# A change to a kernel

A Trainium2 kernel in Tile. Each change is traced through the code before it is run; then its result is given, and at the end why.

## The inputs

From the reference program:

~~~python
D_MODEL = 1024
BATCH = 1
SEQ = 512
DEPTH = 2
CHUNK = 64
N_META = 16
N_HEADS_A = 8
HEAD_DIM = 64
D_A = N_HEADS_A * HEAD_DIM
N_IDX_HEADS = 8
IDX_DIM = HEAD_DIM
TOPK_MAX = 256
POOL_WINDOWS = (2, 4, 8, 16)
N_POOL_GROUPS = len(POOL_WINDOWS)
D_B = D_MODEL // 2
POOL_GROUP_DIM = D_B // N_POOL_GROUPS
Q_BLOCK = 128
ROPE_THETA = 10000.0
EPS = 1e-6
NEG_INF = -1e30
IN_WIDTHS = (D_A, HEAD_DIM, HEAD_DIM, D_A, D_B, D_B, N_IDX_HEADS * IDX_DIM, IDX_DIM, N_IDX_HEADS, 2 * D_MODEL)
D_IN = sum(IN_WIDTHS)
kernel_name = 'hybrid_dsa_pool_gated_block'
_drawn_inputs = setup_inputs
def setup_inputs(seed: int = 0) -> dict:
    key = jax.random.key(seed)
    ks = jax.random.split(key, 12)
    def nrm(k, shape, scale):
        return scale * jax.random.normal(k, shape, jnp.float32)
    return {
        'x': nrm(ks[0], (BATCH, SEQ, D_MODEL), 1.0),
        'meta_tokens': nrm(ks[1], (N_META, D_MODEL), 1.0),
        'norm_gain': 1.0 + nrm(ks[2], (DEPTH, D_MODEL), 0.05),
        'w_in': nrm(ks[3], (DEPTH, D_MODEL, D_IN), D_MODEL ** -0.5),
        'q_norm_gain': 1.0 + nrm(ks[4], (DEPTH, HEAD_DIM), 0.05),
        'k_norm_gain': 1.0 + nrm(ks[5], (DEPTH, HEAD_DIM), 0.05),
        'pool_w': nrm(ks[6], (DEPTH, N_POOL_GROUPS, POOL_GROUP_DIM, POOL_GROUP_DIM), POOL_GROUP_DIM ** -0.5),
        'pool_b': nrm(ks[7], (DEPTH, D_B), 0.02),
        'pool_scale': 1.0 + nrm(ks[8], (DEPTH, D_B), 0.1),
        'w_branch_a': nrm(ks[9], (DEPTH, D_A, D_MODEL), D_A ** -0.5),
        'w_branch_b': nrm(ks[10], (DEPTH, D_B, D_MODEL), D_B ** -0.5),
        'w_out': nrm(ks[11], (DEPTH, D_MODEL, D_MODEL), D_MODEL ** -0.5),
    }
def setup_inputs(seed=0):
    import zlib
    import numpy as np
    out = dict(_drawn_inputs(seed))
    spreads = {}
    factors = {'q_norm_gain': 8.0, 'k_norm_gain': 8.0, 'pool_b': 6.016}
    for name, (base, spread) in spreads.items():
        noise = np.random.default_rng([zlib.crc32(name.encode()), seed]).standard_normal(out[name].shape)
        drawn = base * np.exp(spread * noise) if base else spread * noise
        out[name] = jnp.asarray(drawn.astype(out[name].dtype))
    for name, factor in factors.items():
        out[name] = (out[name] * factor).astype(out[name].dtype)
    return out
~~~

## The kernel

This version passes the check below. Parts that the changes do not touch are left out, as marked.

~~~python
from collections import deque
from contextlib import ExitStack, nullcontext
import concourse.bass as bass
import concourse.tile as tile
from concourse import mybir
from concourse._compat import with_exitstack
F32 = mybir.dt.float32
F32R = mybir.dt.float32r
AF = mybir.ActivationFunctionType
OP = mybir.AluOpType
AX = mybir.AxisListType
D = 1024
KT = D // 128
T = 528
NM = 16
NH = 8
HD = 64
EPS = 1e-6
BIG = 1e30
TAKEN = -3e38
IDX_SCALE = (NH ** -0.5) * (HD ** -0.5)
TOK = [(0, 16), (16, 128), (144, 128), (272, 128), (400, 128)]
HB = 272
NCOL = 968
LB = 6
# ... lines 26 to 35 left out
R_IDX = 3
UF = 2
QI = 3
LEAD = 5
NK = [144, 272, 400, 528]
KPARTS = [[(0, 144)], [(0, 272)], [(0, 400)], [(0, 272), (272, 256)]]
KV = 200
class Metered:
    def __init__(self, engine, cost):
        self.engine, self.cost, self.us = engine, cost, 0.0
    def __getattr__(self, name):
        fn = getattr(self.engine, name)
        def call(*a, **k):
# ... lines 49 to 54 stand in the diff
        n *= d
    return n
def pe_cost(name, out, a, b):
    if name == "transpose":
        return 0.082 if a.dtype == F32R else 0.107
    n = cols(b)
    if a.dtype == F32R:
        return max(n / 2167, 0.107)
    return 4 * n / 2400 / (2 if out.shape[0] <= 64 else 1)
def dve_cost(name, out, a=None, *rest):
    if name == "memset":
        return 0.1
    n = max(cols(out), cols(a))
    return 0.15 + n * (0.00052 if name in ("tensor_copy", "tensor_scalar") else 0.00104)
# ... lines 69 to 75 stand in the diff
    tmp = ctx.enter_context(tc.tile_pool(name="tmp", bufs=2))
    psum = ctx.enter_context(tc.tile_pool(name="psum", bufs=4, space=bass.MemoryType.PSUM))
    ctx.enter_context(tc.manual_schedule(engines={mybir.EngineType.PE, mybir.EngineType.DVE}))
    def f(ap):
        return ap.bitcast(F32)
    BANKS = {"d": 3, "a": 4, "v": 1}
    def bank(tag, dt=F32):
        return psum.tile([128, 512], dt, tag=tag, name=tag, bufs=BANKS[tag])
    def w_rows(w, c0, cols):
        return w.rearrange("(k p) e -> p k e", p=128)[:, :, c0:c0 + cols]
    chunks = []
    mixed, by_dma, plain, keep = set(), set(), set(), set()
    metas = {7: 0, 10: 1}
    for l in range(2):
        wi = w_rows(w_in[l], 0, w_in.shape[2])
        keep |= {len(chunks), len(chunks) + 2}
        chunks.append([(wi[:, :, 2176:2432], 0)])
        plain.add(len(chunks))
        chunks.append([(wi[:, :, 512:640], 0), (wi[:, :, 2688:2816], 128)])
# ... lines 95 to 105 left out
    def w_place():
        c = W["load"]
        W["load"] += 1
        kt = chunks[c][0][0].shape[1]
        raws[c] = [wpool.tile([128, kt // 2, 2048 // kt], F32, tag="raw", name="raw", bufs=4) for s in range(2)]
        return c
    def w_fetch(c, s):
        kt = chunks[c][0][0].shape[1]
        for src, o in chunks[c]:
            nc.sync.dma_start(raws[c][s][:, :, o:o + src.shape[2]], src[:, s * kt // 2:(s + 1) * kt // 2, :])
# ... lines 116 to 128 left out
        return wpool.tile([128, 1024], F32R, tag="w", name="w", bufs=8)
    def w_prep_enqueue(casts_first=False, after=None):
# ... lines 131 to 134 left out
        kt = chunks[c][0][0].shape[1]
        cols = 2048 // kt
# ... lines 137 to 142 left out
        parts = ready[c] = ([], [])
        def split(which):
            t = w_tile().rearrange("p (k e) -> p k e", e=cols)
            parts[which].extend(t[:, k] for k in range(kt // 2))
            return t
        his = {}
        def high(s):
            his[s] = split(0)
            act.copy(his[s], raws[c][s])
        def low(s):
            dve.tensor_sub(split(1), raws[c][s], f(his[s]))
# ... lines 154 to 156 left out
        def second():
            low(0)
            high(1)
        def minus(s):
            t = split(1)
            act.activation(t, raws[c][s], AF.Copy, scale=-1.0)
            gp.dma_start(t, raws[c][s], accum_op=OP.add)
        def plus(s):
            t = split(0)
            act.copy(t, raws[c][s])
# ... lines 167 to 169 left out
        def highs():
            with tc.issue_after(after[0]) if after else nullcontext():
# ... lines 172 to 175 left out
        elif c in by_dma:
            prep_q.extend((lambda: minus(0), lambda: minus(1), lambda: plus(0)))
            if c in metas:
                prep_q.append(lambda: meta_queries(metas[c], raws[c]))
            prep_q.append(lambda: plus(1))
        else:
            prep_q.extend((lambda: high(0), second, lambda: low(1)))
    def mixed_prep(c):
# ... lines 184 to 187 left out
        def hi(n):
            t = w_tile().rearrange("p (s k e) -> p s k e", s=2, k=4)
            ops[n] = t
            act.copy(t[:, 0], blk[src[n]])
        def lo(n):
            dve.tensor_sub(ops[n][:, 1], blk[src[n]], f(ops[n][:, 0]))
        def mix(eng, to, x, y, op):
            eng.tensor_tensor(blk[to], blk[x], blk[y], op=op)
# ... lines 196 to 201 left out
        def i2():
# ... lines 203 to 206 left out
            mix(dve, "a21", "a21", "a22", OP.add)
# ... lines 208 to 226 left out
        def counted(fn):
            def item():
                fn()
# ... lines 230 to 232 left out
        return [counted(fn) for fn in (i0, i1, i2, i3, i4, i5, i6, i7, i8)]
# ... lines 234 to 236 left out
    def chunk(ahead=True):
# ... lines 238 to 240 left out
        if ahead:
            w_prep_enqueue()
# ... lines 243 to 247 left out
    def later(fn, n=2):
        pend.append((count[0] + n, fn))
# ... lines 250 to 265 left out
    def group_done():
        count[0] += 1
        due = [p for p in pend if p[0] <= count[0]]
        for p in due:
            pend.remove(p)
        for p in due:
            p[1]()
        if prep_q and hold[0]:
            hold[0] -= 1
            prep_one()
        half_done()
        spare[0] += FULL * (pe.us - seen[0]) - (dve.us - seen[1])
        spare[0] = min(spare[0], CAP)
        seen[0], seen[1] = pe.us, dve.us
        while spare[0] > 0 and sel:
            before = dve.us
            try:
                next(sel[0])
            except StopIteration:
                sel.popleft()
            spare[0] -= dve.us - before
        seen[1] = dve.us
# ... lines 288 to 295 left out
    start = one.tile([128, 2, D], F32, tag="D", name="start")
    junk, mt = start[:, 0, :], start[:16, 1, :]
    dma = nc.sync.dma_start
    xt = one.tile([128, 4, D], F32, tag="C", name="xt")
    dma(consts[:, :128], c_tab[:, :128])
    dma(xt[:, 0, :D // 2], x[0, 0:128, :D // 2])
# ... lines 302 to 315 left out
        ps = bank("d")
# ... lines 317 to 322 left out
    dma(xt[:, 0, D // 2:], x[0, 0:128, D // 2:])
# ... lines 324 to 331 left out
    ident = consts[:, 0:128]
# ... lines 333 to 339 left out
    act.copy(identr, ident)
    mhalf = one.tile([128, 1], F32, name="mhalf")
    dve.memset(mhalf, -0.5)
    parT = one.tile([128, 32], F32, name="parT")
    rowed = one.tile([128, 6, 5], F32, name="rowed")
    rk0, rstd, ss0, e0, hr, ir = (rowed[:, i] for i in range(6))
    fold = one.tile([128, 32], F32, name="fold")
    psc = one.tile([128, 8], F32, name="psc")
    RES = [one.tile([128, KT, T], F32, tag="R", name="res")]
    dram = ctx.enter_context(tc.tile_pool(name="dram", bufs=1, space=bass.MemoryType.DRAM))
    KK = one.tile([128, 2, T], F32R, name="KK")
# ... lines 351 to 362 left out
        return tmp.tile([128, n], F32, tag=f"sm{n}", name=name, bufs=6)
    def sheet(n, name):
        if n > HB:
            return tmp.tile([128, 544], F32, tag="L", name=name, bufs=LB)
        return tmp.tile([128, HB], F32, tag="tt", name=name, bufs=6)
    def tables(l, keys):
        if keys:
            gk = tmp.tile([128, 64], F32, tag="gk", name="gk", bufs=1)
            gp.tensor_scalar(gk, gains[:, 1, l], -0.125, None, op0=OP.mult)
# ... lines 372 to 377 left out
        gp.tensor_tensor(Cg, ctab, bc(g), op=OP.mult)
        gp.tensor_tensor(Sg.rearrange("p t (a d) -> p t a d", a=2), s4, sw(g), op=OP.mult)
    def inv_rms(o, i, eng=gp):
        half = mhalf[:o.shape[0], :1].to_broadcast(list(o.shape))
        if i is not None:
            eng.tensor_scalar(o, i, EPS, None, op0=OP.add)
        return gp.tensor_tensor(o, o, half, op=OP.pow).ins
    hhi = one.tile([128, KT, T], F32R, name="hhi")
    hlo = one.tile([128, KT, T], F32R, name="hlo")
    H = hhi, hlo
    NF = [None]
    NM = []
    def norm_cols(l, rstd, tiles):
        a, b = TOK[tiles[0]][0], sum(TOK[tiles[-1]])
        rb = bank("a")
        for t in tiles:
            s, m = TOK[t]
            pe.transpose(rb[:, s - a:s - a + m], rstd[:m, t:t + 1].to_broadcast([m, 128]), ident[:m, :m])
        if a == 0:
            NF[0] = [one.tile([128, 4, T], F32, tag=tag, name="nf") for tag in ("Ahi", "Alo")]
        def column(k):
# ... lines 399 to 407 stand in the diff
                column(k)
                end = act.copy(hhi[:, k, a:a + n], nf[k])
            if k >= lag:
                j = k - lag
                (gp if j in pool else dve).tensor_sub(hlo[:, j, a:a + n], nf[j], f(hhi[:, j, a:a + n]))
        return end.ins
    def by_columns(ps, n, passes):
        for p, (h, w) in enumerate(passes):
            for k in range(KT):
# ... lines 417 to 430 stand in the diff
        dst = qm[:, 4 * g:4 * g + 4, :]
        later(lambda: meta_sum(ps, 256, lambda total: q_post(0, total, True, dst, g)), 1)
    def tok_group(t, w):
        e = 256
        s, m = TOK[t]
        ps = bank("d")
        for h in H:
            for k in range(KT):
                pe.matmul(ps[:m, :e], h[:, k, s:s + m], w[0][k][:, :e], start=k == 0 and h is hhi, stop=False)
                if h is hlo and k == 3:
                    half_done()
        for k in range(KT):
            pe.matmul(ps[:m, :e], hhi[:, k, s:s + m], w[1][k][:, :e], start=False, stop=k == KT - 1)
        return ps
    def plain_mm(ps, t, k, raw):
        s, m = TOK[t]
        pe.matmul(ps[:m, :KV], NF[0][k // 4][:, k % 4, s:s + m], raw[k // 4][:, k % 4, :KV], start=k == 0,
                  stop=k == KT - 1)
    def plain_trio(raw, mid):
        pss = [bank("v"), bank("d"), bank("d")]
        for k in range(KT):
# ... lines 452 to 454 left out
        by_columns(pss[0], KV, [(lambda k: NF[0][k // 4][:, k % 4, 0:32], lambda k: raw[k // 4][:, k % 4, :KV])])
        return pss
    def plain_group(t, raw):
        ps = bank("d")
        for k in range(KT):
# ... lines 460 to 463 left out
    def dense(w, mt_, a, n, rhs=H, kt=KT, late=False):
        ps = bank("d")
        c = slice(mt_ * 128, (mt_ + 1) * 128)
        steps = [(w[0], r, k) for k in range(kt) for r in rhs] + [(w[1], rhs[0], k) for k in range(kt)]
        if late:
            steps.sort(key=lambda e: e[2] == kt - 1 if late == "k" else e[1] is rhs[1])
        parts = max(n * kt // 1024, 1)
        for e, (ww, r, k) in enumerate(steps):
            pe.matmul(ps[:, :n], ww[k][:, c], r[:, k, a:a + n], start=e == 0, stop=e == len(steps) - 1)
            if (e + 1) % (len(steps) // parts) == 0 and e + 1 < len(steps):
                (group_done if (e + 1) * 4 // len(steps) == 2 and parts == 4 else half_done)()
        return ps
# ... lines 476 to 482 stand in the diff
        ss = small(1, "ss")
        act.activation(sq[:m], ps[:m, 0:64], AF.Square, scale=HD ** -0.5, accum_out=ss[:m])
        if l == 0:
            act.activation(ss[:m], ss[:m], AF.Relu, bias=e0[:m, t:t + 1])
            gp.tensor_tensor(rk0[:m, t:t + 1], ss[:m], mhalf[:m], op=OP.pow)
            half, raised, plain_ = hr[:m, t:t + 1], ir[:m, t:t + 1], rstd[:m, t:t + 1]
        else:
            rk = small(1, "rk")
            inv_rms(rk[:m], ss[:m])
            half, raised, plain_ = 0.5, IDX_SCALE, 1.0
        t1 = tmp.tile([128, HB], F32, tag="tt", name="t1", bufs=6)
        t2 = tmp.tile([128, HB], F32, tag="tt", name="t2", bufs=6)
        v1 = t1[:m, :128].rearrange("p (g d) -> p g d", g=2)
        for g, (C, S) in enumerate(((Cg, Sg), (ctab, stab))):
            dve.tensor_tensor(v1[:, g], p2[:, g], C[:m, t], op=OP.mult)
            dve.tensor_tensor(t2[:m, 64 * g:64 * g + 64].rearrange("p (a d) -> p a d", a=2),
                              p2[:, g].rearrange("p (a d) -> p a d", a=2)[:, ::-1, :],
                              S[:m, t].rearrange("p (a d) -> p a d", a=2), op=OP.mult)
        if t:
# ... lines 502 to 508 stand in the diff
        else:
            act.activation(VM, ps[:m, 64:128], AF.Copy, scale=half)
            def meta_values():
                rp = bank("a")
                pe.matmul(rp[:, :64], repl, VM, start=True, stop=True)
                for h in range(NH):
                    dve.tensor_scalar(BV[:, h // 2, h % 2, :], rp[:, :64], hmask[:, h:h + 1], None, op0=OP.mult)
            later(meta_values, 3)
        gp.tensor_tensor(t1[:m, :128], t1[:m, :128], t2[:m, :128], op=OP.add)
        ks = tmp.tile([128, 4, 128], F32R, tag="P", name="ks", bufs=PB)
        k4 = ks[:m].rearrange("p (g a) (b d) -> p g a b d", g=2, b=2)
        b1 = v1[:, :, None, :].to_broadcast([m, 2, 2, 64])
        def second():
            if l == 0:
                dve.tensor_tensor(v1, v1, rowed[:m, 0:2, t:t + 1].to_broadcast([m, 2, 64]), op=OP.mult)
            else:
                dve.tensor_scalar(t1[:m, :64], t1[:m, :64], rk[:m], None, op0=OP.mult)
            act.copy(k4[:, :, 0], b1)
        def third():
            dve.tensor_sub(k4[:, :, 1], b1, f(k4[:, :, 0]))
        def trans():
            tp = bank("a", F32R)
            for j in range(4):
                pe.transpose(tp[:, j * 128:j * 128 + m], ks[:m, j, :], identr[:m, :m])
# ... lines 533 to 541 stand in the diff
        t1 = tmp.tile([128, HB], F32, tag="tt", name="t1", bufs=6)
        t2 = tmp.tile([128, HB], F32, tag="tt", name="t2", bufs=6)
        v1 = t1[:m, :256].rearrange("p (h d) -> p h d", h=4)
        C, S = (Cg[:m, t], Sg[:m, t]) if normed else (ctab[:m, t], stab[:m, t])
        dve.tensor_tensor(v1, p3, C[:, None, :].to_broadcast([m, 4, 64]), op=OP.mult)
        dve.tensor_tensor(t2[:m, :256].rearrange("p (h a d) -> p h a d", h=4, a=2), swapped(ps[:m, :256], 4),
                          S.rearrange("p (a d) -> p a d", a=2)[:, None, :, :].to_broadcast([m, 4, 2, 32]), op=OP.mult)
        if normed:
            sq = tmp.tile([128, HB], F32, tag="tt", name="sq", bufs=6)
            act.activation(sq[:m, :256], ps[:m, :256], AF.Square, scale=HD ** -0.5)
            ss = small(4, "ss4")
            rq = small(4, "rq")
        def norms():
            dve.tensor_reduce(ss[:m], sq[:m, :256].rearrange("p (h d) -> p h d", h=4), axis=AX.X, op=OP.add)
            inv_rms(rq[:m] if t == 0 else RQ[:, t - 1, 4 * g:4 * g + 4], ss[:m], dve)
        if normed and t == 0:
            norms()
        gp.tensor_tensor(t1[:m, :256], t1[:m, :256], t2[:m, :256], op=OP.add)
# ... lines 560 to 563 left out
        def second():
            if normed and t == 0:
                dve.tensor_tensor(v1, v1, rq[:m, :, None].to_broadcast([m, 4, 64]), op=OP.mult)
            act.copy(qs[:m, :, 0:64], v1)
            if normed and t:
                norms()
        def third():
            dve.tensor_sub(qs[:m, :, 64:128], v1, f(qs[:m, :, 0:64]))
        def trans():
            tp = bank("a", F32R)
            for h in range(4):
                pe.transpose(tp[:, h * 128:h * 128 + m], qs[:m, h, :], identr[:m, :m])
            act.copy(dst, f(tp).rearrange("p (h c) -> p h c", h=4)[:, :, :m])
        later(second, 1)
        later(third, QN if normed else QI)
        later(trans, QN + 1 if normed else QI + 1)
    SC = {}
    def index_steps(i, g, qS):
        n = NK[i]
        for hh in range(4):
            h = 4 * g + hh
            r = tmp.tile([128, 544], F32, tag="L", name="r", bufs=LB)
            for o, w in KPARTS[i]:
# ... lines 587 to 590 left out
                act.activation(r[:, o:o + e], ps[:, :e], AF.Relu, scale=wab[:, i - 1, h:h + 1])
            later(lambda h=h, r=r: accumulate(i, h, r), 1)
            yield
    def accumulate(i, h, r):
        n = NK[i]
        if h == 0:
            SC[i] = tmp.tile([128, n], F32, tag=f"sc{i}", name=f"sc{i}", bufs=1)
            dve.tensor_scalar(SC[i], r[:, :n], wsg[:, i - 1, 0:1], 0.0, op0=OP.mult, op1=OP.add)
        else:
            dve.scalar_tensor_tensor(SC[i], r[:, :n], wsg[:, i - 1, h:h + 1], SC[i], op0=OP.mult, op1=OP.add)
        if h == NH - 1:
            dve.memset(SC[i][0:64, n - 64:n], -BIG)
            if i % 2:
                sel.append(topk_steps([i - 1, i]))
    X0 = {name: one.tile([128, n], F32, name=f"late_{name}") for name, n in (("w", NH), ("abs", 4), ("sign", 4))}
    def late_weights():
        wp = bank("a")
        w4 = X0["w"].rearrange("p (g a b) -> p a g b", g=2, a=2)
        for a in range(2):
            pe.matmul(wp[64 * a:64 * a + 64, :4].rearrange("p (g b) -> p g b", g=2), ident[:, 64:128], w4[:, a],
                      start=True, stop=True)
        act.activation(X0["abs"], wp[:, :4], AF.Abs, scale=IDX_SCALE)
        act.activation(X0["sign"], wp[:, :4], AF.Sign, scale=-1.0)
    def late_queries(g, raw, now):
        ps = bank("d")
        for k in range(KT):
            for a in range(2):
                pe.matmul(ps[64 * a:64 * a + 64, :128], NF[0][k // 4][:, k % 4, 80:144],
                          raw[k // 4][:, k % 4, 128 * a:128 * a + 128], start=k == 0, stop=k == KT - 1,
                          skip_group_check=True)
        def post():
            p3 = ps[:, :128].rearrange("p (h d) -> p h d", h=2)
            t1 = tmp.tile([128, HB], F32, tag="tt", name="t1", bufs=6)
            t2 = tmp.tile([128, HB], F32, tag="tt", name="t2", bufs=6)
            v1 = t1[:, :128].rearrange("p (h d) -> p h d", h=2)
            dve.tensor_tensor(v1, p3, ctab0[:, None, :].to_broadcast([128, 2, 64]), op=OP.mult)
            dve.tensor_tensor(t2[:, :128].rearrange("p (h a d) -> p h a d", h=2, a=2), swapped(ps[:, :128], 2),
                              stab0.rearrange("p (a d) -> p a d", a=2)[:, None, :, :].to_broadcast([128, 2, 2, 32]),
                              op=OP.mult)
            gp.tensor_tensor(t1[:, :128], t1[:, :128], t2[:, :128], op=OP.add)
            qs = tmp.tile([128, 2, 128], F32R, tag="P", name="qs", bufs=PB)
            dst = tmp.tile([128, 2, 128], F32R, tag="B", name="q0", bufs=8)
            def trans():
                tp = bank("a", F32R)
                for b in range(2):
                    pe.transpose(tp[:, b * 128:b * 128 + 128], qs[:, b, :], identr)
                act.copy(dst, f(tp)[:, :256].rearrange("p (h c) -> p h c", h=2))
            later(lambda: act.copy(qs[:, :, 0:64], v1), 1)
            later(lambda: dve.tensor_sub(qs[:, :, 64:128], v1, f(qs[:, :, 0:64])), QI)
            later(trans, QI + 1)
            later(lambda: fill.append(late_scores(g, dst)), FI - 1)
        if now:
            post()
        else:
            later(post, 1)
    def late_scores(g, q):
        n = NK[0]
        for b in range(2):
# ... lines 649 to 653 left out
            act.activation(r[:, n - 1::-1], ps[:, :n], AF.Relu, scale=X0["abs"][:, e:e + 1])
            later(lambda e=e, r=r: late_sum(e, r), 1)
            yield
    def late_sum(e, r):
        n = NK[0]
        if e == 0:
            SC[0] = tmp.tile([128, n], F32, tag="sc0", name="sc0", bufs=1)
            dve.tensor_scalar(SC[0], r[:, :n], X0["sign"][:, 0:1], 0.0, op0=OP.mult, op1=OP.add)
        else:
            dve.scalar_tensor_tensor(SC[0], r[:, :n], X0["sign"][:, e:e + 1], SC[0], op0=OP.mult, op1=OP.add)
        if e == 3:
            later(late_fold, 1)
    def late_fold():
        n = NK[0]
        ps = bank("a")
        for a in range(2):
            pe.matmul(ps[64:128, :n], ident[:, 64 * a:64 * a + 64], SC[0], start=a == 0, stop=a == 1)
# ... lines 671 to 673 left out
    def topk_steps(tiles):
        for rnd in range(16):
            now = [i for i in tiles if i or rnd < 2]
# ... lines 677 to 684 left out
        for i in tiles:
            dve.tensor_scalar(SC[i], SC[i], TAKEN, BIG, op0=OP.not_equal if i else OP.is_equal, op1=OP.mult)
# ... lines 687 to 692 left out
    def attention(ensure):
        st, pvs, pms, turned = {}, {}, {}, []
        def logits(u):
            i, j = divmod(u, 4)
            if j == 0:
                ensure(i)
                pms[i] = tmp.tile([128, NH, 16], F32, tag="pm", name="pm")
                dve.tensor_scalar(NR[:, i], RQ[:, i], -1.0, None, op0=OP.mult)
            st[u] = []
            for hh in range(2):
                h = 2 * j + hh
                qS = QS[i, h // 4][:, h % 4, :]
                for pi, (o, w) in enumerate(KPARTS[i]):
# ... lines 706 to 709 left out
        def soft(u):
# ... lines 711 to 713 left out
            L = {}
            for hh, pi, o, w, ps in st[u]:
# ... lines 716 to 718 left out
                dve.tensor_tensor_reduce(L[hh][:, o:o + e], ps[:, :e], SC[i][:, n - 1::-1] if i == 0 else SC[i][:, o:o + e], 1.0,
                                         3e38 if pi == 0 else mn[:, hh:hh + 1], op0=OP.add, op1=OP.min,
                                         accum_out=mn[:, hh:hh + 1])
            dve.tensor_tensor(mn, mn, RQ[:, i, 2 * j:2 * j + 2], op=OP.mult)
            for hh in range(2):
                h = 2 * j + hh
                act.activation(L[hh][:, :n], L[hh][:, :n], AF.Exp, scale=NR[:, i, h:h + 1], bias=mn[:, hh:hh + 1],
                               accum_out=sm[:, hh:hh + 1])
            st[u] = L, sm
        def scale(u):
# ... lines 729 to 737 left out
        def turn(u):
            i = u // 4
            L = st[u]
            pts = []
            for b0 in range(1, i + 2, 2):
                bs = [b for b in (b0, b0 + 1) if b <= i + 1]
                tp = bank("a")
# ... lines 745 to 761 left out
        def meta_turn(i):
            tp = bank("a")
# ... lines 764 to 776 left out
        for u in range(-1, 17):
# ... lines 778 to 784 left out
            if u >= 1:
                turned.append(u - 1)
                if u % 4 == 0 or (u > 8 and u % 2 == 0):
                    while turned:
                        values(turned.pop(0))
# ... lines 790 to 799 left out
    def meta_attn(qm):
        ps = bank("a")
# ... lines 802 to 807 left out
        dve.tensor_reduce(mn, ps[:, :16], axis=AX.X, op=OP.min)
        act.activation(lt[:, :16], ps[:, :16], AF.Exp, scale=-1.0, bias=mn, accum_out=sm)
# ... lines 810 to 812 left out
        dve.tensor_scalar(lt[:, :16], lt[:, :16], rs, None, op0=OP.mult)
        yield
        tp = bank("a")
        pe.transpose(tp[:16, :128], lt[:, :16], ident)
        pt = tmp.tile([128, 4, 2, 16], F32, tag="P", name="pt", bufs=PB)
        act.copy(pt[:16], tp[:16, :128].rearrange("p (a b c) -> p a b c", a=4, b=2))
# ... lines 819 to 824 left out
        dve.tensor_tensor(dst, pv[:, :64].rearrange("p (a c) -> p a c", a=4), dst, op=OP.mult)
        split_q.append((0, 16))
        yield
    def sums_of_h(l, s0, n2):
        ts_ = one.tile([128, 2, 2, 4, T // 2], F32R, tag="R", name="hsum")
        c0, c1 = slice(s0, s0 + n2), slice(s0 + n2, s0 + 2 * n2)
        far = dram.tile([128, 2, 2, 2, n2], F32, name=f"far{l}")
        nf = NF[0]
        t1_ = []
        def sums(g):
            k = slice(2 * g, 2 * g + 2)
# ... lines 836 to 840 left out
            act.copy(ts_[:, 1, 0, k, :n2], a1)
            act.copy(ts_[:, 0, 0, k, :n2], b1)
        def lows(g):
            k = slice(2 * g, 2 * g + 2)
# ... lines 845 to 850 left out
        def fetch(w, g):
            if (w, g) == (0, 1):
                back[w, g] = [(slice(k, k + 1), sheet(n2, "hsheet")[:, None, :n2]) for k in (2, 3)]
            else:
                t = tmp.tile([128, T], F32, tag="B", name="hsheet", bufs=8) if w == 0 else sheet(T, "hsheet")
                back[w, g] = [(slice(2 * g, 2 * g + 2), t[:, :2 * n2].rearrange("p (k c) -> p k c", k=2))]
            for k, t in back[w, g]:
                dma(t, far[:, w, g, k.start - 2 * g:k.stop - 2 * g])
        def high(w, g):
            if w == 0 and not t1_:
                t1_.append(one.tile([128, 2, 4, T // 2], F32R, tag="Alo", name="hsum1"))
            for k, t in back[w, g]:
                act.copy(H[0][:, k, c1] if w else t1_[0][:, 0, k, :n2], t)
# ... lines 864 to 885 left out
    ROLES = [(0, 1, 2), (2, 0, 1), (1, 2, 0)]
    NEEDS = {"a11": 1, "a12": 2, "s2": 4, "s1": 5, "s3": 6, "s4": 7, "a22": 8}
    def mix_gates(zb, ta, s0, n2, operands, splits, alos):
        base = popped[0] - progress[W["use"]]
        for q in range(8):
# ... lines 891 to 893 left out
            w_prep_enqueue()
            bs = [bank("d") for _ in range(3)]
            U, S, X = (bs[r] for r in ROLES[q % 3])
            done = [0]
            def product(ps, name, start):
                while progress[c] <= NEEDS[name]:
                    prep_one()
                B, wt = operands[name], ops[name]
                for k in range(4):
                    for e, (x, y) in enumerate(((0, 0), (0, 1), (1, 0))):
                        pe.matmul(ps[:, :n2], wt[:, x, k], B(y, k), start=start and k == e == 0,
                                  stop=k == 3 and e == 2, skip_group_check=True)
            def end():
                done[0] += 1
                group_done()
                while prep_q and (popped[0] < base + 9 * q + LEAD + done[0] * 9 // 7 or (q == 7 and done[0] > 4)):
                    prep_one()
            def gate(eh, t, src, in_sheet):
                j = 2 * q + eh
                cs = slice(s0 + t * n2, s0 + (t + 1) * n2)
                if q < 4:
                    th = src if in_sheet else sheet(n2, "th")[:, :n2]
                    act.activation(th, src, AF.Tanh, scale=0.5)
                    d = zb[:, j, cs]
                    later(lambda: dve.scalar_tensor_tensor(d, th, 1.0, d, op0=OP.add, op1=OP.mult), 2)
                else:
                    act.activation(ta[j - KT][:, cs], src, AF.Tanh, scale=0.5)
            def total(eh, t, ps, part):
                o = sheet(n2, "c")[:, :n2]
                dve.tensor_tensor(o, ps[:, :n2], part, op=OP.add)
                gate(eh, t, o, True)
            def out(ps, name):
                o = sheet(n2, name)[:, :n2]
                act.copy(o, ps[:, :n2])
                return o
            if q >= 4:
                for j in (2 * q - KT, 2 * q + 1 - KT):
                    ta[j] = tmp.tile([128, T], F32, tag="B", name="ta", bufs=8)
# ... lines 932 to 934 left out
            product(X, "a12", True)
# ... lines 936 to 938 left out
            total(0, 0, X, p1)
# ... lines 940 to 942 left out
            end()
            if q == 7:
                alos()
            product(U, "s3", False)
            total(1, 1, U, p5)
            end()
            product(S, "s4", False)
            end()
            product(U, "a22", False)
            total(0, 1, S, u)
            gate(1, 0, U[:, :n2], False)
            end()
# ... lines 955 to 964 stand in the diff
            tp = bank("v" if t == 0 else "a")
# ... lines 966 to 987 stand in the diff
            dve.tensor_tensor(w, w, parT[:, 4 * s + k:4 * s + k + 2, None].to_broadcast([128, 2, KV]), op=OP.mult)
    def x_mm(ps, t, ks):
        s, m = TOK[t]
        for k in ks:
# ... lines 992 to 1021 stand in the diff
        x_mm(ps2, 2, range(2))
        column = norm_cols(0, rstd, (2,))
# ... lines 1024 to 1059 stand in the diff
    room = [None]
    for l in range(2):
        full = [(0, 0, HB, 0), (1, HB, T - HB, 0)]
        halves = full if l == 0 else [(1, 16, T - 16, 0)]
        KI[0] = one.tile([128, 2, T], F32R, tag="C", name="KI")
        kept = dram.tile([128, KT, T], F32, name="kept0") if l == 0 else rows_kept
        def turn_rows(k):
            t = room[0][:, k % 4]
            dve.transpose(t, RES[0][:, k, 16:])
            rows_ = rows_kept.rearrange("(b i) f -> i b f", i=32)
            def leave():
                for a in range(4):
                    dma(rows_[:, :, k * 128 + 32 * a:k * 128 + 32 * a + 32],
                        t[32 * a:32 * a + 32].rearrange("p (b j) -> p b j", j=32))
            later(leave, 1)
        rate[0] = R_IDX
        def index_queries(t, g, w):
            qi = tmp.tile([128, 4, 128], F32R, tag="B", name="qi", bufs=8)
            ps = tok_group(t, w)
            later(lambda: q_post(t, ps, False, qi), 1)
            later(lambda: fill.append(index_steps(t - 1, g, qi)), FI)
# ... lines 1081 to 1084 left out
        else:
            pss = plain_trio(raws[kv], hooks[0])
            w = chunk()
            W["use"] += 1
            for t in (1, 2):
                later(lambda t=t, ps=pss[t]: kv_post(l, t, ps), 1)
            later(lambda ps=pss[0]: meta_sum(ps, KV, lambda total: kv_post(l, 0, total)), 1)
            group_done()
        turns = deque(range(4, KT))
        def late_chunk(g, c, now=False):
            late_queries(g, raws.pop(c), now)
            w_load()
        if l == 0:
# ... lines 1098 to 1108 stand in the diff
            halved = hooks[1]()
            group_done()
            order = ("q", 2), ("k", 3), ("k", 4), ("q", 3), ("q", 4)
        for what, t in order:
            if what == "k":
                ps = plain_group(t, raws[kv])
                later(lambda t=t, ps=ps: kv_post(l, t, ps), 1)
            else:
                index_queries(t, 0, w)
# ... lines 1118 to 1123 stand in the diff
                w_prep_enqueue(True, (halved,))
        w = chunk()
        for t in range(1, 5):
            if t == 1:
                late_chunk(1, early_raw + 2)
            else:
                index_queries(t, 1, w)
            for k in (2 * t - 2, 2 * t - 1) if l == 0 else ():
                dma(kept[:, k, :], RES[0][:, k, :])
            group_done()
        s0, n2 = (0, T // 2) if l == 0 else (16, (T - 16) // 2)
        early, late, last_sum, operands = sums_of_h(l, s0, n2)
        def queries(g):
            w = chunk()
            for t in range(1, 5):
                dst = QS[t - 1, g] = tmp.tile([128, 4, 128], F32R, tag="B", name="qq", bufs=8)
                ps = tok_group(t, w)
                later(lambda t=t, ps=ps, dst=dst: q_post(t, ps, True, dst, g), 1)
                group_done()
        tables(l, False)
        sb = one.tile([128, 4, T], F32, tag="D", name="silb")
        for c in range(2):
            w = chunk()
            for mi in range(2):
                j = 2 * c + mi
                for hf, a, n, o in halves:
                    ps = dense(w, mi, a, n)
                    th = sheet(n, "th")
                    act.activation(th[:, :n], ps[:, :n], AF.Tanh, scale=0.5)
                    later(lambda th=th, ps=ps, j=j, a=a, n=n: dve.scalar_tensor_tensor(
                        sb[:, j, a:a + n], th[:, :n], 1.0, ps[:, :n], op0=OP.add, op1=OP.mult), 1)
                    group_done()
                    if hf and early:
                        early.popleft()()
        pw = tmp.tile([128, 4, 128], F32, tag="B", name="pw", bufs=8)
        nc.sync.dma_start(pw, pool_w[l].rearrange("g c d -> c g d"))
        mhi = one.tile([128, 4, T], F32R, tag="Ahi", name="mhi")
        mlo = one.tile([128, 4, T], F32R, tag="Alo", name="mlo")
        def finish(j, u, cur):
            dve.scalar_tensor_tensor(cur[:, 16:544], cur[:, 16:544], 1.0 / (2 << j), u[:, 16:544], op0=OP.mult,
                                     op1=OP.subtract)
        def mix(j, u, pj, l=l, pw=pw, sb=sb, mhi=mhi, mlo=mlo, halves=halves):
            b = parT[:, 16 + 4 * l + j:17 + 4 * l + j]
            s = psc[:, 4 * l + j:4 * l + j + 1]
            pss = []
            for hf, a, n, o in halves:
                ps = bank("a")
                pe.matmul(ps[:, :n], pw[:, j, :], pj[:, 16 + a:16 + a + n], start=True, stop=True)
                pss.append(ps)
            def second():
                for (hf, a, n, o), ps in zip(halves, pss):
                    d = sb[:, j, a:a + n]
                    dve.scalar_tensor_tensor(d, ps[:, :n], b, d, op0=OP.add, op1=OP.mult)
                    act.activation(mhi[:, j, a:a + n], d, AF.Copy, scale=s)
            def third():
                for hf, a, n, o in halves:
                    dve.scalar_tensor_tensor(mlo[:, j, a:a + n], sb[:, j, a:a + n], s, f(mhi[:, j, a:a + n]),
                                             op0=OP.mult, op1=OP.subtract)
            later(second, 1)
            later(third, 2)
        drain()
        for c in (1, 0):
            w = chunk()
            for mi in (1, 0):
                j = 2 * c + mi
                u = tmp.tile([128, 544], F32, tag="L", name="u", bufs=LB)
                gp.memset(u[:, 0:16], 0.0)
                for hf, a, n, o in full:
                    ps = dense(w, mi, a, n)
                    act.copy(u[:, 16 + a:16 + a + n], ps[:, :n])
                    group_done()
                cur, other = u, None
                for e in range(j + 1):
# ... lines 1197 to 1199 left out
                    gp.tensor_tensor(nxt[:, lo_:544], cur[:, lo_:544], cur[:, lo_ - d:544 - d], op=OP.add)
                    other = cur if cur is not u else None
                    cur = nxt
                gp.tensor_tensor(cur[:, 16:32], cur[:, 16:32], rect[:, j, :], op=OP.mult)
                later(lambda j=j, u=u, cur=cur: finish(j, u, cur), UF + j // 2)
                later(lambda j=j, u=u, cur=cur: mix(j, u, cur), UF + 1 + j // 2)
        zb = one.tile([128, KT, T], F32, tag="C", name="zb")
        ta = {}
        queries(0)
        sa = one.tile([128, 4, T], F32, tag="D", name="sila")
        SIL["a"] = sa
        for c in range(2):
            w = chunk()
            for mi in range(2):
                j = 2 * c + mi
                for hf, a, n, o in halves:
                    ps = dense(w, mi, a, n)
                    th = sheet(n, "th")
                    act.activation(th[:, :n], ps[:, :n], AF.Tanh, scale=0.5)
                    later(lambda th=th, ps=ps, j=j, a=a, n=n: dve.scalar_tensor_tensor(
                        sa[:, j, a:a + n], th[:, :n], 1.0, ps[:, :n], op0=OP.add, op1=OP.mult), 1)
                    group_done()
# ... lines 1222 to 1232 left out
        fill.append(attend())
# ... lines 1234 to 1237 left out
        for c in range(2):
# ... lines 1239 to 1241 left out
            for mi in range(4):
                j = 4 * c + mi
                for hf, a, n, o in halves:
                    ps = dense(w, mi, a, n, (mhi, mlo), 4)
                    act.copy(zb[:, j, a:a + n], ps[:, :n])
                    if late and (l == 1 or hf):
                        late.popleft()()
                    group_done() if hf else half_done()
        hold[0] = 10 ** 6
        last_sum()
        ahi = one.tile([128, 4, T], F32R, tag="Ahi", name="ahi")
        alo = one.tile([128, 4, T], F32R, tag="Alo", name="alo")
        alo_q = []
        def splits():
            while split_q:
                a, n = split_q.pop(0)
                act.copy(ahi[:, :, a:a + n], sa[:, :, a:a + n])
                alo_q.append((a, n))
# ... lines 1260 to 1268 left out
        for c in range(2):
            w = chunk()
            for mi in range(4):
                j = 4 * c + mi
                for hf, a, n, o in (halves if l == 0 else [(0, 16, HB - 16, 0), (1, HB, T - HB, 0)]):
                    ps = dense(w, mi, a, n, (ahi, alo), 4, True)
                    d = ta[j][:, a:a + n]
                    dve.scalar_tensor_tensor(d, d, 1.0, ps[:, :n], op0=OP.add, op1=OP.mult)
                    dve.tensor_add(d, d, zb[:, j, a:a + n])
                    act.copy(hhi[:, j, a:a + n], d)
                    if j < KT - 1:
                        pool_end = gp.tensor_sub(hlo[:, j, a:a + n], d, f(hhi[:, j, a:a + n]))
                    else:
                        dve.tensor_sub(hlo[:, j, a:a + n], d, f(hhi[:, j, a:a + n]))
                    if hf:
                        group_done()
                if c == 0:
                    if mi == 0:
                        RES[0] = one.tile([128, KT, T] if l == 0 else [128, 4, D], F32, tag="R", name="res")
# ... lines 1288 to 1292 left out
        if l == 0:
            with tc.issue_after(pool_end.ins):
                tables(1, True)
            sq = tmp.tile([128, 544], F32, tag="L", name="sqs", bufs=LB)
# ... lines 1297 to 1306 left out
                        t = tmp.tile([128, HB], F32, tag="tt", name="tq", bufs=6)
# ... lines 1308 to 1310 left out
                        t = last[hf] = tmp.tile([128, HB], F32, tag="tt", name="tl", bufs=6)
# ... lines 1312 to 1325 left out
            room[0] = one.tile([128, 4, 512], F32, tag="D", name="turned")
# ... lines 1327 to 1357 left out
                    ot = tmp.tile([128, HB], F32, tag="tt", name="ot", bufs=6)
# ... lines 1359 to 1362 left out
_OUT = (1, 512, 1024)
# ... lines 1364 to 1386 left out
def kernel(**inputs):
# ... lines 1388 to 1396 left out
    for name, a in given:
        arrays[f"in_{name}_dram"] = a
        args.append(nc.dram_tensor(f"in_{name}_dram", a.shape, mybir.dt.from_np(a.dtype), kind="ExternalInput").ap())
    args.append(nc.dram_tensor("out_0_dram", _OUT, F32, kind="ExternalOutput").ap())
# ... lines 1401 to 1404 left out
~~~

## The check

Each version is built for the chip and then run in the instruction-level simulator with its race detector on. The run must end, and the outputs must be finite and agree with the reference within bounds. A version can fail by a data race, a semaphore race, a deadlock, NaN or inf, wrong values, a read of memory that it has not written, or a refusal by the build. The simulator fills memory that was never written with NaN and refuses most reads of bytes that still belong to an earlier tile. Tile gives a tile its slot at its first write; tiles of one tag take their slots in the order in which the code first writes them, while other ready work may be reordered; a deadlock over slots is found when the kernel is built.

## Change 1, to the kernel above

~~~diff
--- before.py
+++ after.py
@@ -49,6 +49,15 @@
             self.us += self.cost(name, *a)
             return fn(*a, **k)
         return call
+class Ordered:
+    def __init__(self, engine, pin):
+        self.engine, self.pin, self.pinned = engine, pin, False
+    def __getattr__(self, name):
+        fn = getattr(self.engine, name)
+        def call(*a, **k):
+            made = fn(*a, **k)
+            return self.pin(made) if self.pinned else made
+        return call
 def cols(ap):
     n = 1
     for d in ap.shape[1:]:
@@ -69,7 +78,7 @@
 @with_exitstack
 def tile_block(ctx: ExitStack, tc: tile.TileContext, x, meta, w_in, pool_w, w_a, w_b, w_out, rows, hgain, c_tab, out):
     nc = tc.nc
-    act, gp = nc.scalar, nc.gpsimd
+    act, gp = (Ordered(engine, tc.keep_in_program_order) for engine in (nc.scalar, nc.gpsimd))
     pe, dve = Metered(nc.tensor, pe_cost), Metered(nc.vector, dve_cost)
     one = ctx.enter_context(tc.tile_pool(name="one", bufs=1))
     wpool = ctx.enter_context(tc.tile_pool(name="wpool", bufs=2))
@@ -399,9 +408,9 @@
             dve.scalar_tensor_tensor(NF[0][k // 4][:, k % 4, a:b], RES[0][:, k, a:b],
                                      parT[:, l * 8 + k:l * 8 + k + 1], rb[:, :b - a], op0=OP.mult, op1=OP.mult)
         return column
-    def norm_half(l, hf, rstd, lag=1, pool=(1, 3, 5, 7), done=False):
+    def norm_half(l, hf, rstd, lag=1, pool=(1, 3, 5, 7)):
         a, n = (0, HB) if hf == 0 else (HB, T - HB)
-        column = (lambda k: None) if done else norm_cols(l, rstd, (0, 1, 2) if hf == 0 else (3, 4))
+        column = norm_cols(l, rstd, (0, 1, 2) if hf == 0 else (3, 4))
         nf = [NF[0][k // 4][:, k % 4, a:a + n] for k in range(KT)]
         for k in range(KT + lag):
             if k < KT:
@@ -417,14 +426,14 @@
                 j = slice(32 * (k % 4), 32 * (k % 4) + 32)
                 pe.matmul(ps[j, :n], h(k), w(k), start=p == 0 and k < 4, stop=p == len(passes) - 1 and k >= 4,
                           skip_group_check=True)
-    def meta_sum(ps, n, then, lag=1):
+    def meta_sum(ps, n, then):
         part = tmp.tile([128, HB], F32, tag="tt", name="part", bufs=6)
         act.copy(part[:, :n], ps[:, :n])
         def add():
             total = bank("a")
             pe.matmul(total[:16, :n], fold[:, :16], part[:, :n], start=True, stop=True)
             then(total)
-        later(add, lag)
+        later(add, 1)
     def meta_queries(g, raw):
         ps = bank("d")
         by_columns(ps, 256, [(lambda k: NM[k // 4][:, k % 4, :], lambda k: raw[k // 4][:, k % 4, :])])
@@ -476,7 +485,7 @@
     def swapped(ap, h):
         return ap.rearrange("p (h a d) -> p h a d", h=h, a=2)[:, :, ::-1, :]
     turned = [None]
-    def kv_post(l, t, ps):
+    def kv_post(l, t, ps, lag=0):
         s, m = TOK[t]
         p2 = ps[:m, :256].rearrange("p (g c) -> p g c", g=2)[:, :, 0:64]
         sq = tmp.tile([128, 64], F32, tag="tt", name="sq", bufs=6)
@@ -502,7 +511,7 @@
             act.activation(V[:, t - 1, :], ps[:, 64:128], AF.Copy, scale=half)
             if t == 1:
                 act.activation(X0["w"], ps[:, 192:200], AF.Copy, scale=plain_)
-                later(late_weights, 2 if l == 0 else 1)
+                later(late_weights, 1)
             else:
                 act.activation(wab[:, t - 2], ps[:, 192:200], AF.Abs, scale=raised)
                 act.activation(wsg[:, t - 2], ps[:, 192:200], AF.Sign)
@@ -533,9 +542,9 @@
             t4 = f(tp).rearrange("p (g j c) -> p g j c", g=2, j=2)
             act.copy(KK[:, :, s:s + m], t4[:, 0, :, :m])
             turned[0] = act.copy(KI[0][:, :, s:s + m], t4[:, 1, :, :m]).ins
-        later(second, 1)
-        later(third, 2)
-        later(trans, 4 if t else 3)
+        later(second, 1 + lag)
+        later(third, 2 + lag)
+        later(trans, 4 + lag)
     def q_post(t, ps, normed, dst, g=0):
         s, m = TOK[t]
         p3 = ps[:m, :256].rearrange("p (h d) -> p h d", h=4)
@@ -955,10 +964,9 @@
             splits()
             ready.pop(c)
     dve.memset(ss0, 1.0)
-    copied, squared = {}, {}
     def x_rows(t):
         return mt if t == 0 else xt[:, t - 1, :]
-    def x_turn(t, parts=(0, 4), on_act=(4,), behind=None):
+    def x_turn(t, parts=(0, 4), on_act=(4,)):
         s, m = TOK[t]
         kk = KT if t == 0 else 4
         for k0 in parts:
@@ -966,22 +974,29 @@
             for k in range(kk):
                 c = (k0 + k) * 128
                 pe.transpose(tp[:, k * m:(k + 1) * m], x_rows(t)[:, c:c + 128], ident[:m, :m])
-            with tc.issue_after(behind) if behind else nullcontext():
-                copied[t] = (act.copy if k0 in on_act else dve.tensor_copy)(
-                    RES[0][:, k0:k0 + kk, s:s + m], tp[:, :kk * m].rearrange("p (k c) -> p k c", k=kk)).ins
+            (act.copy if k0 in on_act else dve.tensor_copy)(
+                RES[0][:, k0:k0 + kk, s:s + m], tp[:, :kk * m].rearrange("p (k c) -> p k c", k=kk))
+    def x_square(t):
+        m = TOK[t][1]
+        act.activation(junk[:m], x_rows(t), AF.Square, scale=D ** -0.5, accum_out=ss0[:m, t:t + 1])
     def x_roots(tiles):
-        for t in tiles:
-            m = TOK[t][1]
-            with tc.issue_after(copied[t - 1]) if t > 2 else nullcontext():
-                squared[t] = act.activation(junk[:m], x_rows(t), AF.Square, scale=D ** -0.5,
-                                            accum_out=ss0[:m, t:t + 1]).ins
         c = slice(tiles[0], tiles[-1] + 1)
-        with tc.issue_after(inv_rms(rstd[:, c], ss0[:, c])):
-            gp.tensor_scalar(e0[:, c], ss0[:, c], EPS, EPS * EPS, op0=OP.mult, op1=OP.add)
-    def row_scales(tiles):
-        c = slice(tiles[0], tiles[-1] + 1)
-        dve.tensor_scalar(hr[:, c], rstd[:, c], 0.5, None, op0=OP.mult)
-        dve.tensor_scalar(ir[:, c], rstd[:, c], IDX_SCALE, None, op0=OP.mult)
+        inv_rms(rstd[:, c], ss0[:, c])
+        gp.tensor_scalar(e0[:, c], ss0[:, c], EPS, EPS * EPS, op0=OP.mult, op1=OP.add)
+        gp.tensor_scalar(hr[:, c], rstd[:, c], 0.5, None, op0=OP.mult)
+        gp.tensor_scalar(ir[:, c], rstd[:, c], IDX_SCALE, None, op0=OP.mult)
+    def split(a, n, between=lambda: None):
+        for b, eng in enumerate((gp, dve)):
+            k, c = slice(4 * b, 4 * b + 4), slice(a, a + n)
+            act.copy(hhi[:, k, c], NF[0][b][:, :, c])
+            eng.tensor_sub(hlo[:, k, c], NF[0][b][:, :, c], f(hhi[:, k, c]))
+            if b == 0:
+                between()
+    def first_split():
+        for b in range(2):
+            NM.append(tmp.tile([128, 4, 32], F32, tag="pm", name="nm"))
+            act.copy(NM[b], NF[0][b][:, :, 0:32])
+        split(0, TOK[2][0])
     def gained(s):
         for k in (0, 2):
             w = raws[kv][s][:, k:k + 2, :KV]
@@ -992,30 +1007,32 @@
             pe.matmul(ps[:m, :KV], RES[0][:, k, s:s + m], raws[kv][k // 4][:, k % 4, :KV], start=k == 0,
                       stop=k == KT - 1)
     def first_keys():
+        act.pinned = gp.pinned = True
         tp = bank("d")
         pe.transpose(tp[:, :32], par, ident[:32, :32])
         dve.tensor_copy(parT, tp[:, :32])
-        x_roots((0, 1))
+        x_square(0)
         x_turn(1, (0,))
+        x_turn(0, (0,), (0,))
         spin(W1)
         gained(0)
         ps1, ps2 = bank("d"), bank("d")
         x_mm(ps1, 1, range(2))
-        x_turn(1, (4,), behind=squared[1])
+        x_square(1)
+        x_turn(1, (4,))
+        x_roots((0, 1))
         x_mm(ps1, 1, range(2, 4))
-        x_turn(0, (0,), ())
         gained(1)
         x_mm(ps1, 1, range(4, 6))
         column = norm_cols(0, rstd, (0, 1))
         for k in range(3):
             column(k)
         x_mm(ps1, 1, range(6, KT))
+        x_square(2)
         x_roots((2,))
         x_turn(2)
         for k in range(3, KT):
             column(k)
-        dve.tensor_scalar(psc, parT[:, 24:32], 0.5, None, op0=OP.mult)
-        dve.tensor_reduce(fold, ident.rearrange("p (j c) -> p c j", j=4), axis=AX.X, op=OP.add)
         tables(0, True)
         ps0 = bank("v")
         by_columns(ps0, KV, [(lambda k: RES[0][:, k, 0:32], lambda k: raws[kv][k // 4][:, k % 4, :KV])])
@@ -1024,36 +1041,34 @@
         x_mm(ps2, 2, range(2, 4))
         for k in range(4):
             column(k)
+        x_square(3)
         x_turn(3)
         for k in range(4, KT):
             column(k)
         x_mm(ps2, 2, range(4, KT))
-        row_scales((0, 1, 2))
         kv_post(0, 1, ps1)
+        x_square(4)
         x_roots((3, 4))
         ps3 = bank("d")
         x_mm(ps3, 3, range(4))
-        kv_post(0, 2, ps2)
-        meta_sum(ps0, KV, lambda total: kv_post(0, 0, total), 2)
+        split(TOK[2][0], 128)
         x_turn(4)
         x_mm(ps3, 3, range(4, KT))
-        halved = norm_half(0, 0, None, KT, (1, 3, 5, 7), True)
-        for b in range(2):
-            NM.append(tmp.tile([128, 4, 32], F32, tag="pm", name="nm"))
-            with tc.issue_after(halved):
-                act.copy(NM[b], NF[0][b][:, :, 0:32])
+        kv_post(0, 2, ps2)
+        meta_sum(ps0, KV, lambda total: kv_post(0, 0, total))
         column = norm_cols(0, rstd, (3, 4))
         ps4 = bank("d")
         x_mm(ps4, 4, range(KT))
-        group_done()
         for k in range(KT):
             column(k)
-        row_scales((3, 4))
-        kv_post(0, 3, ps3)
+        kv_post(0, 3, ps3, 1)
         w_prep_enqueue(True)
         w = chunk()
         W["use"] += 1
-        kv_post(0, 4, ps4)
+        split(HB, T - HB, lambda: kv_post(0, 4, ps4, 1))
+        act.pinned = gp.pinned = False
+        dve.tensor_scalar(psc, parT[:, 24:32], 0.5, None, op0=OP.mult)
+        dve.tensor_reduce(fold, ident.rearrange("p (j c) -> p c j", j=4), axis=AX.X, op=OP.add)
         return w
     hooks = {0: lambda: None}
     rows_kept = dram.tile([T - 16, D], F32, name="kept1")
@@ -1098,11 +1113,9 @@
             late_chunk(0, early_raw, True)
             del raws[kv]
             w_load()
-            halved = norm_half(0, 1, None, KT, (1, 3, 5, 7), True)
             group_done()
             index_queries(2, 0, w)
             group_done()
-            w_prep_enqueue(True, turned)
             order = ("q", 3), ("q", 4)
         else:
             late_chunk(0, early_raw, True)
@@ -1118,6 +1131,8 @@
             if l and t > 2:
                 turn_rows(turns.popleft())
             group_done()
+            if l == 0:
+                w_prep_enqueue(True, turned) if t == 3 else first_split()
             if (what, t) == ("k", 4):
                 del raws[kv]
                 w_load()
~~~

### Trace

**Step 1. Hunks in order.**
- `Ordered` wraps ScalarE and GpSimd. While `pinned`, each instruction goes through `tc.keep_in_program_order`.
- `norm_half` loses `done`.
- `meta_sum` loses `lag`; its `add` is always queued one group later. It touches tag "tt" (`part`) and bank "a" (`total`).
- `kv_post` gains `lag=0`. `late_weights` is queued at 1. `trans` is queued at `4 + lag`, for tile 0 too.
- `x_turn` and `x_roots` lose their `issue_after` edges. `x_square`, `split` and `first_split` are new, and `row_scales` folds into `x_roots` on GpSimd.
- `first_keys` is reordered and pinned. Its `group_done()` goes, the meta sum drops from lag 2 to 1, `kv_post` of tiles 3 and 4 gets lag 1, and `psc` and `fold` move to its end.
- The layer-0 main part drops `norm_half`. `w_prep_enqueue(True, turned)` moves after query tile 3, and `first_split` comes after tile 4.

**Step 2. Are `hhi`/`hlo` written before they are read?** `split(TOK[2][0], 128)` covers columns 144 to 271 and `split(HB, T - HB)` covers 272 to 527. `index_queries` of tiles 2, 3 and 4 reads 144:272, 272:400 and 400:528. Columns 0:144 come from `split(0, TOK[2][0])` after tile 4, and the second index chunk gives `t == 1` to `late_chunk`, which reads `NF`. The ranges cover these reads.

**Step 3. Do `hr`, `ir`, `fold` and `psc` precede their readers?** `x_roots` runs for (0, 1), (2) and (3, 4) before the `kv_post` calls of those tiles. `fold` is written at the end of `first_keys`, and its reader, the matmul in `add`, is traced in a later `group_done`. `psc` reads `parT` and is used in `mix`, much later. The new GpSimd instructions have SBUF operands only, as the Trainium skill's PSUM page requires of that engine.

**Step 4. Is `turned[0]` set when a prep reads it?** `kv_post` of tiles 1 and 2 is traced at count c, taken as 0, so `trans` is due at 4. The enqueue now follows the third `group_done`, so the next `group_done` is count 4, which runs the due items before `prep_one()`. The old code also enqueued at count 3, because `first_keys` held one `group_done`. The body of `half_done` is left out; in both versions one tile's `tok_group` lies between the enqueue and count 4.

**Step 5. PSUM banks.** Tag "d" has 3 banks. `ps3` takes the bank of `spin(W1)`; `ps4` takes `ps1`'s after `kv_post(0, 1, ps1)` is traced; the late-query bank takes `ps2`'s after `kv_post(0, 2, ps2)`. Each previous reader is earlier in the code. `ps0` on "v" follows `x_turn(0)`'s copy and is read by `act.copy(part...)`. No bank wait here points forwards.

**Step 6. Tag "tt", 6 slots, through `first_keys`.** Each `kv_post` writes `sq`, `t1` and `t2` from it. `sq` has one access, and `t2` dies at the GpSimd add. `t1` lives on, because `third` reads it through `b1`: `dve.tensor_sub(k4[:, :, 1], b1, f(k4[:, :, 0]))`. Due counts of `third`, from 0:
- tile 1: 2
- tile 2: 2
- tile 3, lag 1: 3
- tile 4, lag 1: 3

`part` lives until `add`, now due at count 1. Before `kv_post(0, 4)` the live tiles are three `t1` and `part`. Two slots are free: `sq` and `t1` take them, and `t2` follows in `sq`'s slot or in tile 3's freed `t2` slot. On leaving `first_keys`, 5 are live.

**Step 7. `late_chunk(0, early_raw, True)` at count 0.** `post()` runs at once. Its `t1` takes the sixth slot. Its `t2` has none until `part` is released. Is that already a cycle? `part`'s last reader is the PE matmul in `add`. PE has its own program order, and ahead of that matmul at count 1 stands only `late_weights`, fed by ScalarE's `X0["w"]`. `fold` comes from VectorE instructions ahead of `post`. PE can therefore run `add`, `part` frees, and `t2` gets its slot and frees it after the GpSimd add. Late `t1` stays live: `later(lambda: dve.tensor_sub(qs[:, :, 64:128], v1, ...), QI)` makes it due at 3. This step makes progress.

**Step 8. The first `group_done`, count 1.** The due items include `add`, which calls `then(total)`, that is `kv_post(0, 0, total)`, inside this same group. Live in "tt": `t1` of tiles 1, 2, 3 and 4, and late `t1`, so 5 of 6. Tile 0 then writes:
- `sq` in the one free slot, released after the ScalarE Square;
- `t1` in that slot, making 6 live;
- `t2`, for which no slot is left.

Who could release one? Tiles 1 and 2 release at `third`, count 2; tiles 3 and 4 at count 3; late `t1` at count 3; tile 0's own `t1` needs the GpSimd add, which reads the unwritten `t2`. Each of the first five releases hangs on a `dve.tensor_sub` traced after the `dve.tensor_tensor(t2[:m, ...])` that waits.

**Step 9. Can VectorE pass the blocked write?** `tc.manual_schedule(engines={PE, DVE})` keeps VectorE in the code's order, so the `third` of tile 1 stands behind the blocked write. The un-pinning of ScalarE and GpSimd does not help, since no release rests with them alone. Does an earlier `group_done` run the `third`s first? The one in `first_keys` is deleted, and the main part's first is the one after `late_chunk`; the printed code raises `count` only in `group_done`.

**Step 10. The old code as a test of the count.** There `meta_sum` had lag 2, so `add` was due at 2. `pend` keeps insertion order, and tiles 1 and 2 had queued their `third`s earlier, also due at 2. Those ran first and freed two slots, leaving tiles 3 and 4 and late `t1`: 3 live, 3 free. Tile 0 fitted. Dropping the lag while keeping the `third`s at 2 removes exactly that room.

**Step 11. Remaining places.** Tag "P" holds `ks` from `second` to `trans`; its size `PB` is left out, so no sum is made. `halved` is read only in the ("k", 4) branch, which layer 0's order lacks. `NM` is appended by `first_split`, before the later meta chunks need it.

**Step 12. Weighing.** The slot cycle on "tt" rests on printed lines: 6 buffers, six live `t1` tiles, and a seventh tile whose write precedes every release on VectorE's fixed order. It does not depend on timing, and the build's slot allocation should meet it before any run. The forecast is a deadlock at build time. The remaining doubt is in the unseen `half_done` and `chunk` bodies.

Verdict before the run: it deadlocks (chance of passing: 6 in 100).

### Result

The version deadlocked.

~~~text
DeadlockException: Deadlock detected!
Tile raw_635 (needed by I-637, InstDMACopy from kernel.py::124) is waiting for a slot of tag 'raw' (without tag= or offset=, a tile's tag is its name) of pool 'wpool' (bufs=4); all of that tag's slots are held by raw_430, raw_431, raw_434, raw_435.
Tile t2_455 (needed by I-457, InstTensorTensor from kernel.py::50) is waiting for a slot of tag 'tt' of pool 'tmp' (bufs=6); all of that tag's slots are held by t1_281, t1_327, t1_365, t1_391, t1_423, t1_454.
If the tiles on a line above must be live at the same time, raise bufs= for their tag or give some of them another tag.
  line 1416, in kernel: with tile.TileContext(nc) as tc:
~~~

## Trying a fix

Step 8 found it. The message's `t2_455` is tile 0's `t2`; the holders `t1_281`, `t1_327`, `t1_365`, `t1_391` are tiles 1 to 4, `t1_423` the late queries and `t1_454` tile 0. `raw_635` likely follows from stalled VectorE work. Tile 0 must come after two `third`s, with `part` freed earlier.

~~~diff
--- before.py
+++ after.py
@@ -545,5 +545,5 @@
         later(second, 1 + lag)
         later(third, 2 + lag)
-        later(trans, 4 + lag)
+        later(trans, (4 if t else 3) + lag)
     def q_post(t, ps, normed, dst, g=0):
         s, m = TOK[t]
@@ -1056,5 +1056,5 @@
         x_mm(ps3, 3, range(4, KT))
         kv_post(0, 2, ps2)
-        meta_sum(ps0, KV, lambda total: kv_post(0, 0, total))
+        meta_sum(ps0, KV, lambda total: later(lambda: kv_post(0, 0, total), 1))
         column = norm_cols(0, rstd, (3, 4))
         ps4 = bank("d")
@@ -1111,5 +1111,5 @@
             w_load()
         if l == 0:
-            late_chunk(0, early_raw, True)
+            late_chunk(0, early_raw)
             del raws[kv]
             w_load()
~~~

At count 1 `add` frees `part`, so the late pair fits beside four `t1`. At count 2 two `third`s run before tile 0, which then has three free slots. Tile 0's transpose lands at 5 and the late scores at `FI`, as far apart as in the passing version; layer 1 regains its transpose lag too. `total` holds one of four "a" banks a group longer. Tag "P" can peak at 7 against an unseen `PB`, and the pinned order is untested past the deadlock. Chance of passing: 72 in 100.

The patched version passed the check.

The run confirms that the patched version builds and passes, so the two-line stop, the "raw" wait included, is gone; it was not run on a chip. The patch cures the fault. It gives up the late queries' immediate `post()`, the same-group start of tile 0's `kv_post`, and the change's later `trans` for tile 0. No run tested a hunk alone, so whether the `trans` edit or the delayed `post()` was needed is not proven. The plan's demand for two `third`s is stricter than the count of step 8: one ahead of tile 0 would already leave a slot for its `t2`.

## Why change 1 failed

A tile's slot comes free only after its last use, so when every slot of a tag is held, at least one holder's last use must be able to run without the write that waits. A last use cannot when it depends on that write or stands behind it on an engine kept in the code's order; `manual_schedule` keeps VectorE so.

Before the change, the lag 2 of `meta_sum` put tile 0 behind the `third` of tiles 1 and 2, and the `group_done()` in `first_keys` put `late_queries` one count nearer to them. With both gone, tile 0 starts at count 1, after tiles 3 and 4 and the late queries have taken slots and ahead of every `third`.

On a chip. The build stops while the instructions are being ordered, so no program exists and nothing reaches a chip.

The trace in hindsight. Steps 8 and 9 decided it, and both hold: the list of holders, the waiting `t2` and VectorE's fixed order are what the message bears out. Step 10's account of the earlier kernel recounts correctly.

Step 4 left the body of `half_done` open, and step 11 left `PB` open; the stop settles neither, though the patched version passes the check. Step 12's doubt about unseen bodies is settled: they freed no slot in time. The trace did not foresee the first waiting line, on tag "raw".

To carry over. When a change adds, moves or removes a `group_done` or alters a lag, recount for each pool tag which tiles are live when the moved item runs. If no slot is free, check that at least one releasing instruction neither depends on the waiting write nor comes after it on an engine kept in the code's order.
